# A change to a kernel

A Trainium2 kernel in raw Bass. Each change is traced through the code before it is run; then its result is given, and at the end why.

## The inputs

From the reference program:

~~~python
D_MODEL = 2048
BATCH = 1
SEQ = 1024
DEPTH = 1
D_MIX = D_MODEL
D_ATT = D_MIX // 2
ATT_HEAD_DIM = 128
ATT_HEADS = D_ATT // ATT_HEAD_DIM
ROT_DIM = ATT_HEAD_DIM // 4
ROPE_THETA = 500000.0
DILATED_PATTERNS = ((128, 1), (512, 4), (2048, 16))
D_MLSTM = D_MIX - D_ATT
M_HEADS = 4
M_V_DIM = D_MLSTM // M_HEADS
M_QK_DIM = M_V_DIM // 2
M_CHUNK = 64
N_GATES = 4
SPLITS = (D_ATT, D_ATT, D_ATT, D_ATT,
          M_HEADS * M_QK_DIM, M_HEADS * M_QK_DIM,
          D_MLSTM, D_MLSTM, D_MLSTM,
          N_GATES * M_HEADS)
D_IN = sum(SPLITS)
NORM_EPS = 1e-6
NEG = -1e30
kernel_name = "hybrid_dilated_attn_mlstm_encoder"
_drawn_inputs = setup_inputs
def setup_inputs(seed: int = 0) -> dict:
    key = jax.random.key(seed)
    ks = jax.random.split(key, 12)
    f32 = jnp.float32
    x = jax.random.normal(ks[0], (BATCH, SEQ, D_MODEL), f32)
    norm_w = 1.0 + 0.02 * jax.random.normal(ks[1], (DEPTH, D_MODEL), f32)
    w_in = jax.random.normal(ks[2], (DEPTH, D_MODEL, D_IN), f32) * (D_MODEL ** -0.5)
    i_bias = 0.1 * jax.random.normal(ks[3], (DEPTH, 2, M_HEADS), f32)
    f_bias = jnp.linspace(3.0, 6.0, M_HEADS, dtype=f32)[None, None, :] \
        + 0.1 * jax.random.normal(ks[4], (DEPTH, 2, M_HEADS), f32)
    b_gates = jnp.stack([i_bias[:, 0], f_bias[:, 0], i_bias[:, 1], f_bias[:, 1]], axis=1)
    b_gates = b_gates.reshape(DEPTH, N_GATES * M_HEADS)
    q_norm_w = 1.0 + 0.02 * jax.random.normal(ks[5], (DEPTH, ATT_HEAD_DIM), f32)
    k_norm_w = 1.0 + 0.02 * jax.random.normal(ks[6], (DEPTH, ATT_HEAD_DIM), f32)
    m_norm_w = 1.0 + 0.02 * jax.random.normal(ks[7], (DEPTH, D_MLSTM), f32)
    w_out = jax.random.normal(ks[8], (DEPTH, D_MIX, D_MODEL), f32) * (D_MIX ** -0.5)
    return {"x": x, "norm_w": norm_w, "w_in": w_in, "b_gates": b_gates,
            "q_norm_w": q_norm_w, "k_norm_w": k_norm_w, "m_norm_w": m_norm_w,
            "w_out": w_out}
def setup_inputs(seed=0):
    import zlib
    import numpy as np
    out = dict(_drawn_inputs(seed))
    spreads = {}
    factors = {'norm_w': 3.893, 'q_norm_w': 8.0, 'k_norm_w': 8.0, 'm_norm_w': 8.0}
    for name, (base, spread) in spreads.items():
        noise = np.random.default_rng([zlib.crc32(name.encode()), seed]).standard_normal(out[name].shape)
        drawn = base * np.exp(spread * noise) if base else spread * noise
        out[name] = jnp.asarray(drawn.astype(out[name].dtype))
    for name, factor in factors.items():
        out[name] = (out[name] * factor).astype(out[name].dtype)
    return out
~~~

## The kernel

This version passes the check below. Parts that the changes do not touch are left out, as marked.

~~~python
from contextlib import ExitStack
import numpy as np
import concourse.bass as bass
from concourse import mybir
F32 = mybir.dt.float32
F32R = mybir.dt.float32r
ALU = mybir.AluOpType
ACT = mybir.ActivationFunctionType
P = 128
D_MODEL = 2048
SEQ = 1024
KT = D_MODEL // P
HALF = 512
TB = SEQ // P
PIECES = 4
KP = KT // PIECES
BLOCK = KP * P
ATT_HEADS = 8
ROT = 32
M_HEADS = 4
M_PAIRS = 4 * M_HEADS
A_PAIRS = 2 * ATT_HEADS
IN_TILES = 2 * (M_PAIRS + A_PAIRS)
O_TILES = D_MODEL // P
EPS = 1e-6
NEG = -1e30
V1 = 258
MV = 257
STEPS = 2 * TB
CLASSES = 4
EDGE = 16
KEYS = 4 * P + CLASSES * EDGE + P
MASK_A = (2 * CLASSES - 1) * P
MASK_B = KEYS - 4 * P
PRODUCTS = 7
GROUPS = ([(p, 0) for p in range(M_PAIRS)]
# ... lines 37 to 39 left out
NG = len(GROUPS)
STAGE = (0, M_PAIRS, NG - A_PAIRS)
M_FINAL = [[GROUPS.index((4 * j + i, 1)) for i in range(4)] for j in range(M_HEADS)]
A_FINAL = [[GROUPS.index((M_PAIRS + 2 * h + i, 0)) for i in range(2)] for h in range(ATT_HEADS)]
IN_UNITS = PRODUCTS * NG
O_UNITS = 2 * 4 * O_TILES
UNITS = IN_UNITS + O_UNITS
BLOCKS = IN_UNITS + O_UNITS // 2
O_HALVES = 4 * O_TILES
GATE_STREAM = 8
M_START = [PRODUCTS * M_FINAL[j][0] for j in range(M_HEADS)]
A_START = [357 + 18 * h for h in range(ATT_HEADS)]
BUILD_AT = [None] + [PRODUCTS * (g - 1) for g in STAGE[1:]]
Y_AT = IN_UNITS - 6
Y_SPLIT = {-4: (0,), -3: (1,), -2: (2, 3), -1: (4, 5), 0: (6,), 1: (7,), 10: (8,), 13: (9,), 16: (10,), 19: (11,),
# ... lines 55 to 57 left out
O_SLOT = (1, 0, 3, 4, 2)
W_BASE = (NG, NG // 2, NG // 2, NG, NG)
def accumulated(g):
    return g >= STAGE[2] or (g >= STAGE[1] and GROUPS[g][0] < M_PAIRS)
def stores_of(x, g, added):
    step = 2 if x < X3 else 1
    return sum(accumulated(i) == added for i in range(g, -1, -step))
LAST_STORE = (NG - 2, NG - 1, NG - 2, NG - 1, NG - 1, NG - 1)
PLAIN = [stores_of(x, LAST_STORE[x], False) for x in range(6)]
def t_made(n, b):
    return (4 if n < 2 else 1) + b
KEPT = (1, 3, 4, 5)
def chunk_of(n):
    return n if n < TB else STEPS - 1 - n
def prepared_in(u):
    if u + 2 < IN_UNITS:
        return u + 2
    v = u + 2 - IN_UNITS
    return IN_UNITS + v // 2 if v % 2 == 0 and v < O_UNITS else None
def last_unit_of(block):
    return block if block < IN_UNITS else IN_UNITS + 2 * (block - IN_UNITS) + 1
def build_program(nc, xT, w_all, w_gates, vecs, norm_cols, m_cols, att_mask, rope, eye, tri, fin, part, y_dram, t_dram, eps_dram, rows_dram, rs_dram,
                  rot_dram, outT):
    with ExitStack() as ctx:
        def sb(name, shape, dt=F32):
            return ctx.enter_context(nc.sbuf_tensor(name, shape, dt))
        def sem(name):
            return ctx.enter_context(nc.semaphore(name))
        def next_offset():
            return (nc.sbuf_base + 31) // 32 * 32
# ... lines 88 to 96 left out
        A_FL = 12288
# ... lines 98 to 125 left out
        def view(at, n):
            return arena[:, at:at + n]
        def tiles(at):
            return view(at, KP * HALF).rearrange("p (k s) -> p k s", k=KP)
# ... lines 130 to 150 left out
        a_q, a_k = view(2048, 1024), view(3072, 1024)
        prob = view(4096, 2 * KEYS).rearrange("p (i k) -> p i k", i=2)
        pT = view(5504, 6 * 256).rearrange("p (b q) -> p b q", b=6)
        turn = [view(4096, 512), view(4608, 512)]
        v_at = view(5504, 1024)
        eps_rows, qk_rs = tri_m[:, 0, :], tri_m[:, 1, :]
# ... lines 157 to 166 left out
        def y_ring(k):
            return y_raw[k % 4 // 2][:, k % 2, :]
        def y_part(k, early, late):
            if k < 12:
                slot = 1 + k // 2
                return early[:, slot, 2 * (k % 2):2 * (k % 2) + 2, :].rearrange("p i s -> p (i s)")
            return late[:, k - 12, :]
        ps = ctx.enter_context(nc.psum_tensor("ps", [P, 8, HALF], F32))
        psS = ps[:, 4:6, :].rearrange("p b k -> p (b k)")
        def by_class(row):
            return row.rearrange("p (r n) -> p r n", r=CLASSES)
        def to_class(row):
            return row.rearrange("p (n r) -> p r n", r=CLASSES)
        def flat(b):
            return ps[:, b:b + 2, :].rearrange("p b k -> p (b k)")
# ... lines 182 to 187 left out
        ev_d = sem("ev_d")
# ... lines 189 to 249 left out
        a_sq = sem("a_sq")
        a_ss = sem("a_ss")
        a_arg = sem("a_arg")
        a_rms = sem("a_rms")
        a_rs = sem("a_rs")
        rs_out = sem("rs_out")
        bc_in = [sem(f"bc_in{i}") for i in range(2)]
        turn_in = [sem(f"turn_in{i}") for i in range(2)]
        rot_out = [sem(f"rot_out{i}") for i in range(2)]
        a_rot = sem("a_rot")
# ... lines 260 to 271 left out
        a_p = sem("a_p")
        a_t = sem("a_t")
        a_ta = sem("a_ta")
        a_td = sem("a_td")
# ... lines 276 to 284 left out
        def stored(eng, x, g):
            eng.wait_ge((xa if accumulated(g) else xs)[x], 16 * stores_of(x, g, accumulated(g)))
        def tile_done(eng, g, i):
            stored(eng, X4 if i == 0 else X3, g)
            stored(eng, (X2 if i == 0 else X1) + g % 2, g)
        def fin_tile(g, i):
            return fin[2 * GROUPS[g][0] + i].rearrange("h p s -> p h s")
        def halves(row):
            return row.rearrange("p (h s) -> p h s", h=2)
        def store_c11(eng, g, sems, **how):
            eng.wait_ge(ev_a, 2 * g + 2)
            eng.dma_start(fin[2 * GROUPS[g][0], 0], xt[:, X4, :], **how).then_inc(sems[X4], 16)
        def store_c22(eng, g, sems, **how):
            eng.wait_ge(ev_d, 5 * g + 3)
            eng.dma_start(fin[2 * GROUPS[g][0] + 1, 1], xt[:, X3, :], **how).then_inc(sems[X3], 16)
        def store_c21(eng, g, sems, **how):
            eng.wait_ge(ev_d, 5 * g + 4)
            eng.dma_start(fin[2 * GROUPS[g][0] + 1, 0], xt[:, X1 + g % 2, :], **how).then_inc(sems[X1 + g % 2], 16)
        def store_c12(eng, g, sems, **how):
            eng.wait_ge(ev_d, 5 * g + 5)
            eng.dma_start(fin[2 * GROUPS[g][0], 1], xt[:, X2 + g % 2, :], **how).then_inc(sems[X2 + g % 2], 16)
        def out_stored(eng, e):
            eng.wait_ge(xs[e % 6], 16 * (PLAIN[e % 6] + e // 6 + 1))
        @block.sync
        def _(sp):
            def weights(g, i, k, slot):
                p, kh = GROUPS[g]
                sp.dma_start(w_raw[:, slot, :], w_all[(2 * p + i) * PIECES + 2 * kh + k]).then_inc(w_in[slot], 16)
            def x_block(b, blk, kt):
                at = 8 * (b % 2) + 4 * (blk in (B21, B22)) + kt
                half = int(blk in (B12, B22))
                sp.dma_start(stage[blk][:, kt, :], xT[at][:, half * HALF:(half + 1) * HALF]
                             ).then_inc(b11_in[kt] if blk == B11 else b_in[blk], 16)
# ... lines 318 to 330 left out
            def plain_stores(g, n):
                if n == 0 and g >= 1 and not accumulated(g - 1):
                    store_c21(sp, g - 1, xs)
                if n == 1 and g >= 1 and not accumulated(g - 1):
                    store_c12(sp, g - 1, xs)
                if n == 4 and not accumulated(g):
                    store_c11(sp, g, xs)
                if n == 6 and not accumulated(g):
                    store_c22(sp, g, xs)
            def gate_loads(u):
                r, odd = divmod(u - GATE_STREAM + 3, 2)
                if u == 6:
                    sp.wait_ge(tl_done[1], t_made(1, 0))
                    sp.dma_start(g_raw, w_gates).then_inc(gw_in, 16)
                if odd == 0 and 0 <= r < KT:
                    if r == 0:
                        sp.wait_ge(tl_done[4], t_made(4, 0))
                    if r >= 2:
                        sp.wait_ge(xg_sum, r - 1)
                    sp.dma_start(x_ring[:, r % 2, :], xT[r]).then_inc(xg_in[r % 2], 16)
            def gate_stores(u):
                if u == 48:
                    sp.wait_ge(x_cols, 7)
                    sp.dma_start(eps_dram, spread1[0:2 * TB, 0, :]).then_inc(rows_out, 16)
                if u == 66:
                    sp.wait_ge(g_dve, GD_ROWS)
                    for k in range(4):
                        sp.dma_start(rows_dram[k], rows[32 * k:32 * k + M_HEADS, :]).then_inc(rows_out, 16)
            def flat_t(t, n):
                return t[:, n].rearrange("p k s -> p (k s)").bitcast(F32)
            def t_stores(u):
                i, rest = divmod(u - 16, 8)
                if rest in (0, 4) and 0 <= i < len(KEPT):
                    n = KEPT[i]
                    sp.wait_ge(tl_done[n], t_made(n, 0))
                    sp.dma_start(t_dram[i, rest // 4], flat_t((t_hi, t_lo)[rest // 4], n)).then_inc(t_out, 16)
            def t_loads(u):
                off = u - BUILD_AT[2]
                if off - 2 in KEPT:
                    n = off - 2
                    i = KEPT.index(n)
                    sp.wait_ge(prod, PRODUCTS * (STAGE[2] - 1) + n + 1)
                    for part_, t in enumerate((t_hi, t_lo)):
                        sp.dma_start(flat_t(t, n), t_dram[i, part_]).then_inc(t_in[i], 16)
            def build_loads(b, off):
# ... lines 376 to 389 left out
            def mlstm_loads(j, at):
                g = M_FINAL[j]
                n, odd = divmod(at - 18, 2)
                if odd == 0 and 0 <= n < STEPS:
# ... lines 394 to 396 left out
                    else:
                        sp.wait_ge(rows_out, 80)
                        sp.wait_ge(tl_done[1], t_made(1, 1))
                    sp.dma_start(spread[n % 2], rows_dram[d::2, j, c * P:(c + 1) * P].unsqueeze(0)
                                 .to_broadcast([P, 2, P])).then_inc(spread_in[n % 2], 16)
                if at == 10:
                    if j > 0:
                        sp.wait_ge(m_g, 2 * j)
                    else:
                        sp.wait_ge(tl_done[3], t_made(3, 1))
                    tile_done(sp, g[0], 0)
                    sp.dma_start(halves(vst[0]), fin_tile(g[0], 0)).then_inc(v_in[0], 16)
                    tile_done(sp, g[0], 1)
                    sp.dma_start(halves(vst[1]), fin_tile(g[0], 1)).then_inc(v_in[1], 16)
                if at == 18:
                    if j > 0:
                        sp.wait_ge(m_x, 16 * j)
                        sp.wait_ge(m_ops, 16 * j)
                    else:
                        sp.wait_ge(tl_done[1], t_made(1, 1))
                    tile_done(sp, g[1], 0)
                    sp.dma_start(halves(kT), fin_tile(g[1], 0)).then_inc(k_in, 16)
                    tile_done(sp, g[1], 1)
                    sp.dma_start(halves(qT), fin_tile(g[1], 1)).then_inc(q_in, 16)
                if at == 25:
                    if j > 0:
                        sp.wait_ge(m_out, 16 * j)
                    else:
                        sp.wait_ge(tl_done[4], t_made(4, 1))
                    for e in range(2):
                        tile_done(sp, g[2], e)
                        sp.dma_start(halves(gate[:, e * SEQ:(e + 1) * SEQ]), fin_tile(g[2], e)).then_inc(o_in[e], 16)
                if at == 32:
                    sp.wait_ge(m_vtr, 2 * j + 2)
                    for e in range(2):
                        tile_done(sp, g[3], e)
                        sp.dma_start(halves(vst[e]), fin_tile(g[3], e)).then_inc(v_in[e], 16)
                if at == 61:
                    sp.wait_ge(m_y, 2 * j + 2)
                    sp.dma_start(y_dram[2 * j:2 * j + 2].rearrange("e p t -> p e t"),
                                 gate.rearrange("p (e t) -> p e t", e=2)).then_inc(m_out, 16)
            def attention_loads(h, at):
                g = A_FINAL[h]
                if at == -4:
                    if h == 0:
                        sp.wait_ge(tl_done[0], t_made(0, 2))
                        sp.wait_ge(tl_done[2], t_made(2, 2))
                        sp.wait_ge(tl_done[6], t_made(6, 2))
                        sp.wait_ge(m_out, 16 * M_HEADS)
                        sp.wait_ge(m_t, 16 * M_HEADS)
                        sp.dma_start(eps_rows[0:2 * TB], eps_dram).then_inc(rows_out, 16)
                        sp.dma_start(view(7040, MASK_A + 8 * MASK_B), att_mask).then_inc(a_mask, 16)
                        sp.dma_start(view(11776, 512).rearrange("p (i n) -> p i n", i=2),
                                     rope.rearrange("i p n -> p i n")).then_inc(a_mask, 16)
                    else:
                        sp.wait_ge(a_rope, 2 * h)
                    tile_done(sp, g[0], 1)
                    sp.dma_start(halves(raw_a), fin_tile(g[0], 1)).then_inc(q_raw, 16)
                    tile_done(sp, g[1], 0)
                    sp.dma_start(halves(raw_b), fin_tile(g[1], 0)).then_inc(k_raw, 16)
                if at == 2:
                    if h > 0:
                        sp.wait_ge(a_t, 16 * h)
                    for i, to in enumerate(turn):
                        src = fin[2 * GROUPS[g[i]][0] + 1 - i]
                        for k in range(2):
                            sp.dma_start(to[k * 2 * ROT:(k + 1) * 2 * ROT, 0:256],
                                         src[k, 0:ROT].rearrange("r (q n) -> (r q) n", q=2)).then_inc(turn_in[i], 16)
                if at == 3:
                    sp.wait_ge(a_rs, h + 1)
                    for i in range(2):
                        sp.dma_start(rs_dram[h, i].rearrange("r b n -> b r n"),
                                     qk_rs[i * TB:(i + 1) * TB].rearrange("p (r n) -> p r n", r=CLASSES)
                                     ).then_inc(rs_out, 16)
                if at in (5, 6):
                    i = at - 5
                    sp.wait_ge(rs_out, 32 * (h + 1))
                    sp.wait_ge(a_ss, h + 1)
                    sp.dma_start((a_q, a_k)[i], rs_dram[h, i].rearrange("r b n -> (r b n)").unsqueeze(0)
                                 .to_broadcast([P, SEQ])).then_inc(bc_in[i], 16)
                if at == 4:
                    if h > 0:
                        sp.wait_ge(a_pv, 4 * h)
                    tile_done(sp, g[0], 0)
                    sp.dma_start(halves(v_at), fin_tile(g[0], 0)).then_inc(v_raw, 16)
                if at == 6:
                    if h > 0:
                        sp.wait_ge(a_out, 16 * h)
                    tile_done(sp, g[1], 1)
                    sp.dma_start(halves(ystage), fin_tile(g[1], 1)).then_inc(z_raw, 16)
                if at == 22:
                    sp.wait_ge(a_y, 4 * h + 4)
                    sp.dma_start(y_dram[ATT_HEADS + h], ystage).then_inc(a_out, 16)
            def y_load(k):
                if k < 4:
                    sp.wait_ge(prod, PRODUCTS * (NG - 1) + 1)
                else:
                    sp.wait_ge(y_lo, k - 3)
                if k < ATT_HEADS:
                    sp.wait_ge(m_out, 16 * M_HEADS)
                else:
                    sp.wait_ge(a_out, 16 * (k - ATT_HEADS + 1))
                sp.dma_start(y_ring(k), y_dram[k]).then_inc(y_in[k % 4], 16)
            def out_weights(i):
                slot = O_SLOT[i % 5]
                if i < 5:
                    sp.wait_ge(lo_done, IN_UNITS - (9, 4, 4, 4, 2)[i] + 1)
                    sp.wait_ge(s_done, 4 * NG)
                else:
                    sp.wait_ge(lo_done, IN_UNITS + i - 4)
                tile, piece = IN_TILES + i % (2 * O_TILES) // 2, 2 * (i // (2 * O_TILES)) + i % 2
                sp.dma_start(w_raw[:, slot, :], w_all[tile * PIECES + piece]).then_inc(w_in[slot], 16)
            def residual(e):
                if e < 3:
                    sp.wait_ge(lo_done, IN_UNITS)
                    sp.wait_ge(s_done, 4 * NG)
                else:
                    sp.wait_ge(o_done, e - 2)
                if e < O_HALVES // 2:
                    src = xT[e // 2][:, e % 2 * HALF:(e % 2 + 1) * HALF]
                else:
                    out_stored(sp, e - O_HALVES // 2)
                    src = part[e - O_HALVES // 2]
                sp.dma_start(s_tmp[:, e % 3, :], src).then_inc(r_in[e % 3], 16)
            def out_store(e):
                sp.wait_ge(o_done, e + 1)
                if e < O_HALVES // 2:
                    dst = part[e]
                else:
                    f = e - O_HALVES // 2
                    dst = outT[f // 2][:, f % 2 * HALF:(f % 2 + 1) * HALF]
                sp.dma_start(dst, xt[:, e % 6, :]).then_inc(xs[e % 6], 16)
# ... lines 529 to 605 left out
        def _(pe):
# ... lines 607 to 665 left out
            def on_all_partitions(out, column):
                return nc.tensor.transpose(out, column.to_broadcast([P, P]), ident[:])
            def gates_and_norm(u):
                r, odd = divmod(u - GATE_STREAM - 1, 2)
# ... lines 670 to 700 left out
            def m_value_transposes(j, half):
                pe.wait_ge(v_in[half], 16 * (2 * j + 1))
                if half == 1:
                    pe.wait_ge(m_v, 2 * j + 1)
                elif j > 0:
                    pe.wait_ge(m_y, 2 * j)
                else:
                    pe.wait_ge(g_dve, 1)
                for b in range(TB):
                    t = nc.tensor.transpose(flat(2)[:, b * P:(b + 1) * P], vst[half][:, b * P:(b + 1) * P], ident[:])
                t.then_inc(m_vtr, 1)
# ... lines 712 to 743 left out
            def m_output_transposes(j, e):
                pe.wait_ge(m_hn, 8 * j + 8)
                pe.wait_ge(m_v, 2 * j + 2)
                if e == 1:
                    pe.wait_ge(m_y, 2 * j + 1)
                for b in range(TB):
                    t = nc.tensor.transpose(flat(2)[:, b * P:(b + 1) * P],
                                            hbuf[:, b * 256 + e * P:b * 256 + (e + 1) * P], ident[:])
                t.then_inc(m_htr, 1)
            def mlstm_pe(j, at):
                if at in (12, 14):
                    m_value_transposes(j, (at - 12) // 2)
                n, odd = divmod(at - 20, 2)
                if odd == 0:
                    if 1 <= n <= STEPS:
                        step_products(j, n - 1)
                    if 0 <= n < STEPS:
                        step_inputs(j, n)
                if at in (57, 59):
                    m_output_transposes(j, (at - 57) // 2)
            def square_sums(h):
# ... lines 765 to 771 left out
                for r in range(2 * TB):
                    src = (a_q, a_k)[r // TB][:, r % TB * P:(r % TB + 1) * P]
                    mm = nc.tensor.matmul(ps[0:2 * TB, 4, 0:P], pick[:, 2 * TB - 1 - r:4 * TB - 1 - r], src,
                                          start=r == 0, stop=r == 2 * TB - 1)
                mm.then_inc(a_ss, 1)
            def value_transposes(h):
                pe.wait_ge(a_vs, h + 1)
# ... lines 779 to 809 left out
            def prob_transposes(g, i):
# ... lines 811 to 817 left out
                for b in range(4):
                    t = nc.tensor.transpose(ps[:, 2, b * P:(b + 1) * P], prob[:, i % 2, b * P:(b + 1) * P], ident[:])
                t.then_inc(a_t, 1)
                nc.tensor.transpose(ps[:, 3, 0:P], prob[:, i % 2, KEYS - P:KEYS], ident[:])
                nc.tensor.transpose(ps[0:CLASSES * EDGE, 3, P:2 * P], prob[:, i % 2, 4 * P:KEYS - P], ident[:]
                                    ).then_inc(a_t, 1)
            def values(g, j):
                h, c = j // 2, 2 * (j % 2)
# ... lines 826 to 837 left out
            def attention_pe(h, at):
                if at == 1:
                    square_sums(h)
                if 0 <= at - 10 < 8:
                    scores(h, at - 10)
                if at == 11:
                    value_transposes(h)
                if 0 <= at - 12 < 8:
                    prob_transposes(h, at - 12)
                if at in (14, 16, 18, 20):
                    values(h, (at - 14) // 2)
# ... lines 849 to 859 left out
        def _(act):
            def weight_hi(b):
                src = block_source(act, b)
                if b >= 3:
                    act.wait_ge(prod, last_unit_of(b - 3) + 1)
                nc.scalar.copy(w_hi[:, b % 3, :], src).then_inc(hi_done, 1)
            def evict(u):
                g, n = divmod(u, PRODUCTS)
                if n == 0:
                    act.wait_ge(prod, u + 1)
                    if g >= 2:
                        stored(act, X1 + g % 2, g - 2)
                    nc.scalar.copy(xt[:, X1 + g % 2, :], ps[:, u % 2, :]).then_inc(ev_a, 1)
                if n == 2:
                    act.wait_ge(prod, u + 1)
                    if g >= 1:
                        stored(act, X4, g - 1)
                    nc.scalar.copy(xt[:, X4, :], ps[:, u % 2, :]).then_inc(ev_a, 1)
            def scale_x(b, blk):
                for kt in range(KP):
                    if blk == B11:
                        act.wait_ge(b11_in[kt], 16 * (b + 1))
                    else:
                        act.wait_ge(b_in[blk], 16 * KP * (b + 1))
                    at = 8 * (b % 2) + 4 * (blk in (B21, B22)) + kt
                    nc.scalar.activation(stage[blk][:, kt, :], stage[blk][:, kt, :], ACT.Copy, scale=ncol[:, at:at + 1]
                                         ).then_inc(pre[blk], 1)
# ... lines 887 to 906 left out
            def build(b, off):
                for blk, at in ((B11, -10), (B12, -9), (B22, -8), (B21, -5)):
                    if off == at and (b, blk) != (2, B12):
                        scale_x(b, blk)
                n = {1: 0, 3: 2, 4: 1, 5: 3, 6: 4, 8: 6, 9: 5}.get(off)
                if n is not None and not (b == 2 and n in KEPT):
                    t_high(b, n)
            def gates_and_norm(u):
# ... lines 915 to 944 left out
                if u == 68:
                    act.wait_ge(g_pe, 1)
                    for d in range(2):
                        src = ps[:, 5, :].rearrange("p (c r) -> p c r", r=64)[:, :, 32 * d:32 * d + M_HEADS]
                        nc.scalar.activation(e_cols[:, :, d, :], src, ACT.Exp, scale=-1.0).then_inc(g_act, 1)
            def m_step(j, n):
                c, d, i = chunk_of(n), n // TB, n % 2
                act.wait_ge(m_t, 16 * j + n + 1)
                if 16 * j + n >= 2:
                    act.wait_ge(m_upd, 16 * j + n - 1)
                nc.scalar.activation(chunkbuf[:, i, 0, :], chunkbuf[:, i, 0, :], ACT.Exp, bias=g_cols[:, c, d, j:j + 1]
                                     ).then_inc(m_w, 1)
                act.wait_ge(m_w, 16 * j + n + 1)
                act.wait_ge(m_x, 16 * j + n + 1)
                end = 0 if d else P - 1
                nc.scalar.activation(chunkbuf[:, i, 3, :], ps[:, 7, 0:P], ACT.Copy,
                                     scale=chunkbuf[:, i, 0, end:end + 1]).then_inc(m_kw, 1)
            def m_square_sums(j, part_):
                for c in range(4 * part_, 4 * part_ + 4):
                    if c == 0:
                        act.wait_ge(m_h, 16 * j + 16)
                    nc.scalar.activation(chunkbuf[:, 0, 0:2, :].rearrange("p k t -> p (k t)"),
                                         hbuf[:, c * 256:(c + 1) * 256], ACT.Square,
                                         accum_out=m_sq[:, c:c + 1]).then_inc(m_ss, 1)
                    act.wait_ge(m_ss, 8 * j + c + 1)
                if part_ == 1:
                    nc.scalar.activation(m_rt[:], m_sq[:], ACT.Sqrt, bias=vec[:, 7:8], scale=1.0 / 256
                                         ).then_inc(m_rms, 1)
# ... lines 973 to 987 left out
            def exponentials(g, i):
                act.wait_ge(a_m, 16 * g + 2 * i + 2)
                nc.scalar.activation(prob[:, i % 2, 0:KEYS], prob[:, i % 2, 0:KEYS], ACT.Exp,
                                     bias=mins[:, i % 2:i % 2 + 1], scale=-1.0,
                                     accum_out=sums[:, i % 2:i % 2 + 1]).then_inc(a_e, 1)
            def normalised(g, i):
                act.wait_ge(a_r, 8 * g + i + 1)
                nc.scalar.activation(prob[:, i % 2, 0:KEYS], prob[:, i % 2, 0:KEYS], ACT.Copy,
                                     scale=sums[:, 2 + i % 2:3 + i % 2]).then_inc(a_p, 1)
            def take_probs(g, i):
                act.wait_ge(a_t, 16 * g + 2 * i + 1)
                if i % 2 == 0 and i > 0:
                    act.wait_ge(a_pv, 4 * g + i // 2)
                nc.scalar.copy(pT[:, 0:4, (i % 2) * P:(i % 2 + 1) * P], ps[:, 2, :].rearrange("p (b q) -> p b q", q=P)
                               ).then_inc(a_ta, 1)
            def attention_act(h, at):
                if at == 0:
                    if h > 0:
                        act.wait_ge(a_s, 8 * h)
                    act.wait_ge(q_raw, 16 * (h + 1))
                    nc.scalar.activation(a_q, raw_a, ACT.Square).then_inc(a_sq, 1)
                    act.wait_ge(k_raw, 16 * (h + 1))
                    nc.scalar.activation(a_k, raw_b, ACT.Square).then_inc(a_sq, 1)
                if at == 2:
                    act.wait_ge(a_arg, h + 1)
                    nc.scalar.activation(qk_rs[0:2 * TB], qk_rs[0:2 * TB], ACT.Sqrt).then_inc(a_rms, 1)
                if at == 12:
                    act.wait_ge(a_vtr, 3 * h + 1)
# ... lines 1016 to 1022 left out
            def softmax_act(h, at):
                if 0 <= at - 12 < 8:
                    normalised(h, at - 12)
                if 0 <= at - 13 < 8:
                    take_probs(h, at - 13)
                if 0 <= at - 11 < 8:
                    exponentials(h, at - 11)
            def y_high(k):
                act.wait_ge(y_in[k % 4], 16 * (k // 4 + 1))
                if k < 12:
                    act.wait_ge(prod, PRODUCTS * (NG - 1) + 2 + k // 2)
                if k == 12:
                    act.wait_ge(a_pv, 4 * ATT_HEADS)
                    act.wait_ge(a_s, 8 * ATT_HEADS)
                nc.scalar.copy(y_part(k, t_hi, y_late_hi), y_ring(k)).then_inc(y_hi, 1)
# ... lines 1038 to 1072 left out
        def _(dve):
# ... lines 1074 to 1080 left out
            def weight_lo(b):
                src = block_source(dve, b)
                dve.wait_ge(hi_done, b + 1)
                nc.vector.tensor_tensor(w_lo[:, b % 3, :], src, w_hi[:, b % 3, :].bitcast(F32), ALU.subtract
                                        ).then_inc(lo_done, 1)
# ... lines 1086 to 1110 left out
            def s_one(g):
                dve.wait_ge(w_in[0], 16 * (g + 1))
                dve.wait_ge(w_in[1 + g % 2], 16 * (g // 2 + 1))
                if g >= 1:
                    dve.wait_ge(lo_done, 7 * (g - 1) + 5)
                    dve.wait_ge(s_done, 4 * (g - 1) + 2)
                nc.vector.tensor_tensor(s_tmp[:, 0, :], w_raw[:, 0, :], w_raw[:, 1 + g % 2, :], ALU.add
                                        ).then_inc(s_done, 1)
            def s_two(g):
                dve.wait_ge(w_in[3], 16 * (g + 1))
                if g >= 1:
                    dve.wait_ge(lo_done, 7 * (g - 1) + 2)
                dve.wait_ge(s_done, 4 * g + 1)
                nc.vector.tensor_tensor(s_tmp[:, 1, :], s_tmp[:, 0, :], w_raw[:, 3, :], ALU.subtract
                                        ).then_inc(s_done, 1)
            def s_three(g):
                if g >= 1:
                    dve.wait_ge(lo_done, 7 * (g - 1) + 7)
                nc.vector.tensor_tensor(s_tmp[:, 2, :], w_raw[:, 3, :], w_raw[:, 0, :], ALU.subtract
                                        ).then_inc(s_done, 1)
            def s_four(g):
                dve.wait_ge(w_in[4], 16 * (g + 1))
                dve.wait_ge(lo_done, 7 * g + 4)
                dve.wait_ge(s_done, 4 * g + 2)
                nc.vector.tensor_tensor(s_tmp[:, 2, :], w_raw[:, 4, :], s_tmp[:, 1, :], ALU.subtract
                                        ).then_inc(s_done, 1)
            def t_one(b, kt):
                dve.wait_ge(pre[B11], 4 * b + kt + 1)
                dve.wait_ge(pre[B12], 4 * b + kt + 1)
                nc.vector.tensor_tensor(t1_at[:, kt, :], stage[B12][:, kt, :], stage[B11][:, kt, :], ALU.subtract
                                        ).then_inc(t1_done, 1)
            def t_two(b, kt):
                dve.wait_ge(pre[B22], 4 * b + kt + 1)
                dve.wait_ge(t1_done, 4 * b + kt + 1)
                nc.vector.tensor_tensor(t2_at[:, kt, :], stage[B22][:, kt, :], t1_at[:, kt, :], ALU.subtract
                                        ).then_inc(t2_done, 1)
            def t_three(b, kt):
                dve.wait_ge(t1_done, 4 * b + kt + 1)
                dve.wait_ge(pre[B22], 4 * b + kt + 1)
                nc.vector.tensor_tensor(stage[B12][:, kt, :], stage[B22][:, kt, :], stage[B12][:, kt, :], ALU.subtract
                                        ).then_inc(t3_done, 1)
            def t_four(b, kt):
                dve.wait_ge(tl_done[2], t_made(2, b))
                dve.wait_ge(t2_done, 4 * b + kt + 1)
                nc.vector.tensor_tensor(stage[B21][:, kt, :], stage[B21][:, kt, :], t2_at[:, kt, :], ALU.subtract
                                        ).then_inc(t4_done, 1)
            def t_low(b, n):
                dve.wait_ge(th_done[n], t_made(n, b))
                if n == 1:
                    dve.wait_ge(t2_done, 4 * b + 4)
                if n == 4:
                    dve.wait_ge(t1_done, 4 * b + 4)
                if b == 1 and n in KEPT:
                    dve.wait_ge(t_out, 32 * len(KEPT))
                nc.vector.tensor_tensor(t_lo[:, n], t_src[n], t_hi[:, n].bitcast(F32), ALU.subtract
                                        ).then_inc(tl_done[n], 1)
            def build(b, off):
                if b == 1:
                    build_sums(off)
                n = {1: 0, 3: 2, 4: 1, 5: 3, 6: 4, 8: 6, 9: 5}.get(off)
                if n is not None and not (b == 2 and n in KEPT):
                    t_low(b, n)
# ... lines 1173 to 1186 left out
            def g_step(ins):
                ins.then_inc(g_dve, 1)
                count[0] += 1
                dve.wait_ge(g_dve, count[0])
            def gates_and_norm(u):
                raw, li, f, m, t, wi = gr
                if u == 7:
# ... lines 1194 to 1196 left out
                    nc.vector.tensor_tensor(to[:, :, M_HEADS:2 * M_HEADS], dup[:, :, 0:M_HEADS],
                                            to[:, :, 0:M_HEADS].bitcast(F32), ALU.subtract).then_inc(gw_split, 1)
                r, odd = divmod(u - GATE_STREAM, 2)
                if odd == 0 and 0 <= r < KT:
# ... lines 1201 to 1293 left out
            def m_values(j, half):
                dve.wait_ge(m_vtr, 2 * j + half + 1)
                if j > 0:
                    dve.wait_ge(m_upd, 16 * j)
                nc.vector.tensor_tensor(v1[:, :, half * P:(half + 1) * P], flat(2).rearrange("p (c d) -> p c d", d=P),
                                        rsrk[:].unsqueeze(2).to_broadcast([P, TB, P]), ALU.mult).then_inc(m_v, 1)
            def m_mask(j, n):
                d, i = n // TB, n % 2
                dve.wait_ge(spread_in[i], 16 * (8 * j + n // 2 + 1))
                if 16 * j + n >= 2:
                    dve.wait_ge(m_kw, 16 * j + n - 1)
                    dve.wait_ge(m_num, 16 * j + n - 1)
                    dve.wait_ge(m_ops, 16 * j + n - 1)
                if n == 0 and j > 0:
                    dve.wait_ge(m_rms, j)
                nc.vector.tensor_tensor(chunkbuf[:, i, 0, :], spread[i][:, 0, :], tri_m[:, d, :], ALU.add).then_inc(m_t, 1)
# ... lines 1310 to 1350 left out
            def m_gates(j, e):
                dve.wait_ge(m_act, 4 * j + 3 + e)
                at = gate[:, e * SEQ:(e + 1) * SEQ]
                nc.vector.scalar_tensor_tensor(at, vst[e], mcol[:, 2 * j + e:2 * j + e + 1], at, ALU.mult, ALU.mult
                                               ).then_inc(m_g, 1)
            def m_normalise(j):
                dve.wait_ge(m_rms, j + 1)
                nc.vector.reciprocal(m_iv[:], m_rt[:]).then_inc(m_rs, 1)
                dve.wait_ge(m_rs, j + 1)
                for c in range(TB):
                    nc.vector.tensor_scalar(hbuf[:, c * 256:(c + 1) * 256], hbuf[:, c * 256:(c + 1) * 256],
                                            m_iv[:, c:c + 1], None, ALU.mult).then_inc(m_hn, 1)
            def m_outputs(j, e):
                dve.wait_ge(m_htr, 2 * j + e + 1)
                if e == 0:
                    dve.wait_ge(m_g, 2 * j + 2)
                at = gate[:, e * SEQ:(e + 1) * SEQ]
                nc.vector.tensor_tensor(at, flat(2), at, ALU.mult).then_inc(m_y, 1)
            def mlstm_dve(j, at):
                if at == 12 and j == 0:
                    dve.wait_ge(tl_done[6], t_made(6, 1))
                    dve.wait_ge(x_cols, 5)
                    nc.vector.tensor_copy(v1[:, :, 256:258], rk[:].unsqueeze(2).to_broadcast([P, TB, 2])).then_inc(prep, 1)
                if at in (13, 15):
                    m_values(j, (at - 13) // 2)
# ... lines 1376 to 1398 left out
            def rotate(h, i):
                to = turn[i]
                at = 8 * h + 4 * i
                dve.wait_ge(turn_in[i], 32 * (h + 1))
                if h == 0 and i == 0:
                    dve.wait_ge(a_mask, 32)
                nc.vector.memset(spare[:, 0:1], 0.0)
                nc.vector.stream_shuffle(to[:, 256:512], to[:, 0:256], mask=[r ^ 2 for r in range(ROT)]
                                         ).then_inc(a_rot, 1)
                dve.wait_ge(a_rot, at + 1)
                nc.vector.scalar_tensor_tensor(to[:, 0:256], to[:, 0:256], vec[:, 3 + 2 * i:4 + 2 * i], cos4,
                                               ALU.mult, ALU.mult).then_inc(a_rot, 1)
                nc.vector.scalar_tensor_tensor(to[:, 256:512], to[:, 256:512], vec[:, 4 + 2 * i:5 + 2 * i], sin4,
                                               ALU.mult, ALU.mult).then_inc(a_rot, 1)
                dve.wait_ge(a_rot, at + 3)
                nc.vector.tensor_tensor(to[:, 0:256], to[:, 0:256], to[:, 256:512], ALU.add).then_inc(a_rot, 1)
            def normed(h, i):
                raw, out, w = (raw_a, a_q, scaled_w) if i == 0 else (raw_b, a_k, vec[:, 1:2])
                dve.wait_ge(turned[i], 16 * (h + 1))
                dve.wait_ge(bc_in[i], 16 * (h + 1))
                nc.vector.scalar_tensor_tensor(by_class(out), to_class(raw), w, by_class(out),
                                               ALU.mult, ALU.mult).then_inc(a_rope, 1)
            def masked(g, i):
                h, c = divmod(i, CLASSES)
                dve.wait_ge(a_s, 8 * g + i + 1)
                if i >= 2:
                    dve.wait_ge(a_t, 16 * g + 2 * i - 2)
                if g == 0 and i == 0:
                    dve.wait_ge(a_mask, 32)
                nc.vector.memset(spare[:, 0:1], 0.0)
                at = P * (CLASSES - 1 - c)
                nc.vector.tensor_tensor_reduce(prob[:, i % 2, 0:4 * P], psS[:, 0:4 * P], mask_a[:, at:at + 4 * P], 1.0,
                                               -3 * NEG, ALU.add, ALU.min, mins[:, 2 + i % 2:3 + i % 2]
# ... lines 1432 to 1437 left out
            def reciprocal(g, i):
                dve.wait_ge(a_e, 8 * g + i + 1)
                nc.vector.reciprocal(sums[:, 2 + i % 2:3 + i % 2], sums[:, i % 2:i % 2 + 1]).then_inc(a_r, 1)
            def take_probs(g, i):
                dve.wait_ge(a_t, 16 * g + 2 * i + 2)
                if i % 2 == 0 and i > 0:
                    dve.wait_ge(a_pv, 4 * g + i // 2)
                nc.vector.tensor_copy(pT[:, 4:6, (i % 2) * P:(i % 2 + 1) * P],
                                      ps[:, 3, 0:256].rearrange("p (b q) -> p b q", q=P)).then_inc(a_td, 1)
            def softmax_dve(h, at):
                if 0 <= at - 12 < 8:
                    reciprocal(h, at - 12)
                if 0 <= at - 11 < 8:
                    masked(h, at - 11)
                if 0 <= at - 13 < 8:
                    take_probs(h, at - 13)
            def attention_dve(h, at):
# ... lines 1455 to 1462 left out
                if at == 2:
                    dve.wait_ge(a_ss, h + 1)
                    if h > 0:
                        dve.wait_ge(rs_out, 32 * h)
                    if h == 0:
                        dve.wait_ge(rows_out, 96)
                    nc.vector.scalar_tensor_tensor(by_class(qk_rs[0:2 * TB]), to_class(ps[0:2 * TB, 4, 0:P]), 1.0 / P,
                                                   to_class(eps_rows[0:2 * TB]), ALU.mult, ALU.add).then_inc(a_arg, 1)
                if at == 3:
                    dve.wait_ge(a_rms, h + 1)
                    nc.vector.reciprocal(qk_rs[0:2 * TB], qk_rs[0:2 * TB]).then_inc(a_rs, 1)
                if at in (15, 17, 19, 21):
                    j = (at - 15) // 2
# ... lines 1476 to 1484 left out
                if at == 12:
# ... lines 1486 to 1488 left out
                    dve.wait_ge(a_vtr, 3 * h + 3)
                    nc.vector.tensor_copy(vedge[0:CLASSES * EDGE],
                                          ps[0:CLASSES * EDGE, 6, 0:256].rearrange("p (h d) -> p h d", d=P)
                                          ).then_inc(a_vd, 1)
            def y_low(k):
                dve.wait_ge(y_hi, k + 1)
                nc.vector.tensor_tensor(y_part(k, t_lo, y_late_lo), y_ring(k), y_part(k, t_hi, y_late_hi).bitcast(F32),
                                        ALU.subtract).then_inc(y_lo, 1)
            def output(e):
                dve.wait_ge(prod, IN_UNITS + e // 2 * 4 + 2 + e % 2 + 1)
                dve.wait_ge(r_in[e % 3], 16 * (e // 3 + 1))
                if e < 6:
                    stored(dve, e, LAST_STORE[e])
                else:
                    out_stored(dve, e - 6)
                nc.vector.tensor_tensor(xt[:, e % 6, :], ps[:, e % 2, :], s_tmp[:, e % 3, :], ALU.add
                                        ).then_inc(o_done, 1)
# ... lines 1506 to 1552 left out
                for k in Y_SPLIT.get(v, ()):
                    y_low(k)
                if u < IN_UNITS:
                    g, n = divmod(u, PRODUCTS)
                    if n == 2:
                        s_four(g)
                    if g + 1 < NG:
                        if n == 3:
                            s_one(g + 1)
                        if n == 4:
                            s_two(g + 1)
                        if n == 6:
                            s_three(g + 1)
            output(O_HALVES - 1)
        @block.gpsimd
        def _(pool):
            def t_three(b, kt):
                pool.wait_ge(t1_done, 4 * b + kt + 1)
                pool.wait_ge(pre[B22], 4 * b + kt + 1)
                nc.gpsimd.tensor_tensor(stage[B12][:, kt, :], stage[B22][:, kt, :], stage[B12][:, kt, :], ALU.subtract
                                        ).then_inc(t3_done, 1)
            def t_four(b, kt):
                pool.wait_ge(tl_done[2], t_made(2, b))
                pool.wait_ge(t2_done, 4 * b + kt + 1)
                nc.gpsimd.tensor_tensor(stage[B21][:, kt, :], stage[B21][:, kt, :], t2_at[:, kt, :], ALU.subtract
                                        ).then_inc(t4_done, 1)
            def added(g, n):
                if n == 0 and g >= 1 and accumulated(g - 1):
                    store_c21(pool, g - 1, xa, accum_op=ALU.add)
                if n == 1 and g >= 1 and accumulated(g - 1):
                    store_c12(pool, g - 1, xa, accum_op=ALU.add)
                if n == 4 and accumulated(g):
                    store_c11(pool, g, xa, accum_op=ALU.add)
                if n == 6 and accumulated(g):
                    store_c22(pool, g, xa, accum_op=ALU.add)
            def squares(u):
                r, odd = divmod(u - GATE_STREAM - 1, 2)
                if odd == 0 and 0 <= r < KT:
                    pool.wait_ge(xg_sq, r + 1)
                    if r == 0:
                        nc.gpsimd.tensor_copy(sq_acc, x_ring[:, 0, :]).then_inc(xg_sum, 1)
                    else:
                        pool.wait_ge(xg_sum, r)
                        nc.gpsimd.tensor_tensor(sq_acc, sq_acc, x_ring[:, r % 2, :], ALU.add).then_inc(xg_sum, 1)
            def turned_rows(h, at):
                if at in (4, 5):
                    i = at - 4
                    pool.wait_ge(a_rot, 8 * h + 4 * i + 4)
                    pool.dma_start(rot_dram[h, i], turn[i][:, 0:256]).then_inc(rot_out[i], 16)
                if at in (5, 6):
                    i = at - 5
                    pool.wait_ge(rot_out[i], 16 * (h + 1))
                    pool.wait_ge(a_sq, 2 * h + 2)
                    pool.dma_start(halves((raw_a, raw_b)[i][0:ROT]),
                                   rot_dram[h, i].rearrange("(s r q) n -> r s (q n)", s=2, q=2)).then_inc(turned[i], 16)
            for u in range(UNITS):
                if u <= IN_UNITS + 1:
                    g, n = divmod(u, PRODUCTS)
                    added(g, n) if g < NG or n < 2 else None
                for h in range(ATT_HEADS):
                    turned_rows(h, u - A_START[h])
                if u == 0:
                    for kt in range(KP):
                        t_three(0, kt)
                if u == 2:
                    for kt in range(KP):
                        t_four(0, kt)
                squares(u)
GD_SPLIT = 8
GD_INTER = GD_SPLIT + 3 + TB + 2 + TB
GD_ROWS = GD_INTER + 8
GD_COLS = GD_ROWS + 3
TURNED = [i + s * (ROT // 2) for i in range(ROT // 2) for s in range(2)]
def shape_constants():
    pos = np.arange(SEQ, dtype=np.float32)
    inv = (500000.0 ** (-np.arange(0, ROT, 2, dtype=np.float32) / ROT)).astype(np.float32)
    ang = (pos[:, None] * inv[None, :]).astype(np.float32).T
    c, s = np.cos(ang), np.sin(ang)
    rope = np.stack([np.concatenate([c, c]), np.concatenate([-s, s])]).astype(np.float32)
    rope = np.ascontiguousarray(rope[:, TURNED].reshape(2, ROT, 2, 2, SEQ // 4).transpose(0, 2, 1, 3, 4))
    rope = rope.reshape(2, P, SEQ // 4)
    def entry(rel):
        n = np.zeros(rel.shape)
        for window, dil in ((128, 1), (512, 4), (2048, 16)):
            n += (rel % dil == 0) & (np.abs(rel) // dil <= window // (2 * dil))
        return np.where(n > 0, -np.log(np.maximum(n, 1)), -NEG)
    query, place = np.arange(P)[:, None], np.arange(P)[None, :]
    tables = [entry(4 * (place - query) + diff) for diff in range(1 - CLASSES, CLASSES)]
    for half in range(2):
        for own in range(CLASSES):
            edges = np.full((P, EDGE, CLASSES), -NEG)
            for c in range(CLASSES):
                e = place[:, :EDGE] + (P if half == 0 else -EDGE)
                if c != own:
                    edges[:, :, c] = entry(4 * (e - query) + c - own)
            tables.append(edges.reshape(P, EDGE * CLASSES))
            tables.append(entry(4 * (place + (P if half == 0 else -P) - query)))
    table = np.concatenate(tables, axis=1).astype(np.float32)
    s_, t_ = np.arange(P)[:, None], np.arange(P)[None, :]
    tri = np.stack([np.where(s_ <= t_, 0.0, NEG), np.where(s_ >= t_, 0.0, NEG)], axis=1).astype(np.float32)
    return rope, table, np.eye(P, dtype=np.float32), tri
def weight_pieces(w):
    n = w.shape[1] // P
    return w.reshape(PIECES, KP, P, n, P).transpose(3, 0, 2, 1, 4).reshape(n * PIECES, P, KP * P)
def kernel(x, norm_w, w_in, b_gates, q_norm_w, k_norm_w, m_norm_w, w_out):
# ... lines 1658 to 1668 left out
    for at, k in ((0, 0), (64, 1), (32, 2), (96, 3)):
# ... lines 1670 to 1675 left out
    for h in range(ATT_HEADS):
        turned = [P * h + i for i in TURNED + list(range(ROT, P))]
        cols += [va[:, P * h:P * (h + 1)], qa[:, turned], ka[:, turned], za[:, P * h:P * (h + 1)]]
    wo = w_out[0].reshape(2, D_MODEL // 2, D_MODEL)[::-1].reshape(D_MODEL, D_MODEL)
# ... lines 1680 to 1683 left out
    for i, weight in enumerate((q_norm_w[0], k_norm_w[0])):
        vecs[:ROT, i], vecs[ROT:, i] = 1.0, weight[ROT:]
        own, other = weight[TURNED], weight[[(d + ROT // 2) % ROT for d in TURNED]]
        vecs[:, 3 + 2 * i] = _np.tile(_np.repeat(own, 2), 2)
        vecs[:, 4 + 2 * i] = _np.tile(_np.repeat(other, 2), 2)
    arrays = {
        "xT_dram": _np.ascontiguousarray(x[0].T).reshape(KT, P, SEQ),
        "w_all_dram": w_all,
        "w_gates_dram": _np.ascontiguousarray(gates.reshape(KT, P, P).transpose(1, 0, 2)).reshape(P, KT * P),
# ... lines 1693 to 1701 left out
    args = [nc.dram_tensor(n, a.shape, _mybir.dt.float32, kind="ExternalInput").ap() for n, a in arrays.items()]
    fin = nc.dram_tensor("fin_dram", (IN_TILES, 2, P, HALF), _mybir.dt.float32, kind="Internal").ap()
    part = nc.dram_tensor("part_dram", (O_HALVES // 2, P, HALF), _mybir.dt.float32, kind="Internal").ap()
    y_dram = nc.dram_tensor("y_dram", (KT, P, SEQ), _mybir.dt.float32, kind="Internal").ap()
    rs_dram = nc.dram_tensor("rs_dram", (ATT_HEADS, 2, CLASSES, TB, P // CLASSES), _mybir.dt.float32, kind="Internal").ap()
    rot_dram = nc.dram_tensor("rot_dram", (ATT_HEADS, 2, P, 256), _mybir.dt.float32, kind="Internal").ap()
    eps_dram = nc.dram_tensor("eps_dram", (2 * TB, P), _mybir.dt.float32, kind="Internal").ap()
    rows_dram = nc.dram_tensor("rows_dram", (4, M_HEADS, SEQ), _mybir.dt.float32, kind="Internal").ap()
    t_dram = nc.dram_tensor("t_dram", (len(KEPT), 2, P, BLOCK * KP), _mybir.dt.float32, kind="Internal").ap()
    outT = nc.dram_tensor("outT_dram", (O_TILES, P, SEQ), _mybir.dt.float32, kind="ExternalOutput").ap()
    build_program(nc, *args, fin, part, y_dram, t_dram, eps_dram, rows_dram, rs_dram, rot_dram, outT)
    r = _run(nc, [arrays], core_ids=[0])
    return _np.ascontiguousarray(r.results[0]["outT_dram"].reshape(D_MODEL, SEQ).T).reshape(1, SEQ, D_MODEL)
~~~

## The check

Each version is built for the chip and then run in the instruction-level simulator with its race detector on. The run must end, and the outputs must be finite and agree with the reference within bounds. A version can fail by a data race, a semaphore race, a deadlock, NaN or inf, wrong values, a read of memory that it has not written, or a refusal by the build. The simulator fills memory that was never written with NaN and refuses most reads of bytes that still belong to an earlier tile. The race detector takes semaphore waits and drains, with what follows from them, as order. Queue order serves between TensorE's matmuls and transposes, except in the row-tile case below; on another engine it does not order a compute instruction's write after an earlier compute instruction's read, whatever the distance. It also counts as data races, when nothing orders them, two engines on one PSUM bank and 32-partition quadrant, reads included; two matmuls from different row tiles of one tiling mode into one bank and quadrant; and two Pool instructions in which different Q7 cores both read or both write the same 16 partitions, the cores being counted from each operand's start partition. A wait on an engine's compute instruction covers its earlier compute instructions. Most reads of SBUF or PSUM bytes last written under another tensor's name are refused, padding included.

## Change 1, to the kernel above

~~~diff
--- before.py
+++ after.py
@@ -454,26 +454,6 @@
                     sp.dma_start(halves(raw_a), fin_tile(g[0], 1)).then_inc(q_raw, 16)
                     tile_done(sp, g[1], 0)
                     sp.dma_start(halves(raw_b), fin_tile(g[1], 0)).then_inc(k_raw, 16)
-                if at == 2:
-                    if h > 0:
-                        sp.wait_ge(a_t, 16 * h)
-                    for i, to in enumerate(turn):
-                        src = fin[2 * GROUPS[g[i]][0] + 1 - i]
-                        for k in range(2):
-                            sp.dma_start(to[k * 2 * ROT:(k + 1) * 2 * ROT, 0:256],
-                                         src[k, 0:ROT].rearrange("r (q n) -> (r q) n", q=2)).then_inc(turn_in[i], 16)
-                if at == 3:
-                    sp.wait_ge(a_rs, h + 1)
-                    for i in range(2):
-                        sp.dma_start(rs_dram[h, i].rearrange("r b n -> b r n"),
-                                     qk_rs[i * TB:(i + 1) * TB].rearrange("p (r n) -> p r n", r=CLASSES)
-                                     ).then_inc(rs_out, 16)
-                if at in (5, 6):
-                    i = at - 5
-                    sp.wait_ge(rs_out, 32 * (h + 1))
-                    sp.wait_ge(a_ss, h + 1)
-                    sp.dma_start((a_q, a_k)[i], rs_dram[h, i].rearrange("r b n -> (r b n)").unsqueeze(0)
-                                 .to_broadcast([P, SEQ])).then_inc(bc_in[i], 16)
                 if at == 4:
                     if h > 0:
                         sp.wait_ge(a_pv, 4 * h)
@@ -1595,6 +1575,27 @@
                         pool.wait_ge(xg_sum, r)
                         nc.gpsimd.tensor_tensor(sq_acc, sq_acc, x_ring[:, r % 2, :], ALU.add).then_inc(xg_sum, 1)
             def turned_rows(h, at):
+                g = A_FINAL[h]
+                if at == 2:
+                    if h > 0:
+                        pool.wait_ge(a_t, 16 * h)
+                    for i, to in enumerate(turn):
+                        src = fin[2 * GROUPS[g[i]][0] + 1 - i]
+                        for k in range(2):
+                            pool.dma_start(to[k * 2 * ROT:(k + 1) * 2 * ROT, 0:256],
+                                         src[k, 0:ROT].rearrange("r (q n) -> (r q) n", q=2)).then_inc(turn_in[i], 16)
+                if at == 3:
+                    pool.wait_ge(a_rs, h + 1)
+                    for i in range(2):
+                        pool.dma_start(rs_dram[h, i].rearrange("r b n -> b r n"),
+                                     qk_rs[i * TB:(i + 1) * TB].rearrange("p (r n) -> p r n", r=CLASSES)
+                                     ).then_inc(rs_out, 16)
+                if at in (5, 6):
+                    i = at - 5
+                    pool.wait_ge(rs_out, 32 * (h + 1))
+                    pool.wait_ge(a_ss, h + 1)
+                    pool.dma_start((a_q, a_k)[i], rs_dram[h, i].rearrange("r b n -> (r b n)").unsqueeze(0)
+                                 .to_broadcast([P, SEQ])).then_inc(bc_in[i], 16)
                 if at in (4, 5):
                     i = at - 4
                     pool.wait_ge(a_rot, 8 * h + 4 * i + 4)
~~~

### Trace

1. Inventory of the diff.
Hunk 1 removes three blocks from `attention_loads` on SP. `at == 2` is four loads of `fin` rows into `turn[0]`, `turn[1]` (arena 4096..5119), semaphore `turn_in`. `at == 3` is two stores of `qk_rs` to `rs_dram`, semaphore `rs_out`. `at in (5, 6)` is two broadcast loads of `rs_dram` into `a_q`, `a_k`, semaphore `bc_in`.
Hunk 2 puts the same blocks, with the same waits and counts, at the head of `turned_rows` on Pool and adds `g = A_FINAL[h]`. The blocks of `rot_dram` at 4, 5 and 6 follow them.

2. Legality and counts.
The moved transfers are DRAM to SBUF, SBUF to DRAM and a broadcast source, all float32, with no transpose. The Trainium skill restricts the plain DMA transpose to SP and ACT, and none is used here. Per head `turn_in[i]` still gets 2*16 = 32, matching `turn_in[i], 32 * (h + 1)`. `rs_out` gets 32, matching `32 * (h + 1)`; `bc_in[i]` gets 16. All increments of each semaphore moved together, so the totals hold.

3. Can Pool block itself?
Pool runs `added(g, n)` and then `turned_rows` in each unit. For h = 0, A_START is 357. At u = 360 Pool waits `a_rs` 1, made by DVE at its own at = 3 after ACT's square root at at = 2. Those need `a_ss` from PE at 358 and `rows_out` from SP. The evictions on the way wait for stores of earlier groups, which Pool issued before 360. At u = 362 Pool waits `rs_out`, fed by its own DMAs already issued, then `a_rot` 8 from DVE. For h = 1 at u = 377, `a_t` 16 comes from head 0 at at = 19, that is u = 376. In the printed lines no wait points forward to a later Pool item. Some PE and DVE lines are left out; no cycle shows.

4. The waits that stayed behind.
The moved read is `src = fin[2 * GROUPS[g[i]][0] + 1 - i]`: tile 1 of g[0] for i = 0, tile 0 of g[1] for i = 1, both halves k = 0, 1, rows 0:32. On SP it followed, in the same queue at at = -4, `tile_done(sp, g[0], 1)` and `tile_done(sp, g[1], 0)`. Those waits on `xa` still sit on SP. On Pool for h = 0 the block has no wait at all, since `a_t` is waited only if h > 0. Question: does anything else order Pool at u = 359 after the accumulating stores of those tiles?

5. Which stores.
Part of GROUPS is left out. NG is 64 and STAGE[2] is 48, so with the pairs in order head 0 has groups 48 and 49, consistent with SP's at = -4 at u = 353. Both are accumulated, so Pool stores them. Tile 1 of group 48 is c22 (u = 342) and c21 (u = 343). Tile 0 of group 49 is c11 (n = 4, u = 347) and c12 (n = 1 of g = 50, u = 351). Pool issues the c12 store with `accum_op=ALU.add` to `fin[2 * GROUPS[49][0], 1]`, completion on `xa[X2 + 1]`.

6. What Pool has waited for by u = 359.
At 354: `ev_a` 102. At 356: `ev_d` 253. At 357: `ev_d` 254. At 358: `ev_d` 255. It has no wait on any `xa`. Through `ev_a` 102, ACT's evictions of group 50 are covered. At n = 0 ACT did `stored(act, X1 + g % 2, g - 2)`, which is c21 of group 48; at n = 2 it did `stored(act, X4, g - 1)`, which is c11 of group 49. Those two stores are ordered. c22 of group 48 uses the single slot X3, reused by DVE in group 49; that eviction's wait is in left-out lines.

7. c12 of group 49.
Its slot is X2 + 49 % 2 = X2 + 1. Group 50 uses X2 + 0, so the slot is next reused in group 51, whose c12 store comes at u = 358 + 7 = 365. Reuse therefore gives no order by u = 359. The other waiter is SP's `tile_done(sp, g[1], 0)` at 353; it reaches others by `k_raw`. ACT waits `k_raw` at at = 0 (u = 357), and PE's `square_sums` is at u = 358, DVE's `a_ss` wait at u = 359. Does `ev_d` 255 depend on any of these? It is the eviction of group 50, whose last product is unit 356. PE issues that before `square_sums(0)`, and its weights are prepared about two units ahead, before ACT's at = 0. No printed link runs from `k_raw` to `ev_d` 255.

8. Does the queue help?
Both the accumulating store and the load are now issued from Pool. The Trainium skill, on the DMA engines, says two DMAs through the same engine or queue are not ordered as write then read, and that only the completion semaphore orders them. So the k = 1 load of `turn[1]` reads `fin[2 * GROUPS[49][0], 1, 0:32]` while the c12 add may still be landing: an unordered DRAM write and read.

9. Later heads.
For h = 1, ACT waits `k_raw` 32 at u = 375 and does `normalised(0, 7)` at u = 376. That feeds `a_p`, the last transposes and `a_t` 16, provided `prob_transposes` waits `a_p` in its left-out lines. Pool's `a_t` wait then inherits SP's `tile_done`. The gap is therefore at head 0.

10. Overlays at head 0.
`turn` covers arena 4096..5119. SP's at = -4 also waited for `tl_done[0]`, `[2]`, `[6]`, `m_out` and `m_t`. Third-build DVE work is earlier than `ev_d` 255, so it is covered. Whether `gate`, read by the DMA counted in `m_out`, overlaps is in left-out lines; that stays open.

11. The remaining moved blocks.
`rs_dram` stores wait `a_rs`, and the broadcasts wait `rs_out` and `a_ss`; these name their producers themselves. Overwriting `a_q` is ordered after `square_sums` reads it by `a_ss`. DVE's rewrite of `qk_rs` waits `rs_out` 32*h. These close.

12. Weighing.
No refusal or cycle is found. The fault is the head 0 load of `fin` without `tile_done`, present on every run because no semaphore path exists in the printed lines. Values may well come out right, since the store was issued eight units earlier, but the race detector needs an order. The forecast is a data race in DRAM between the c12 accumulate of group 49 and Pool's load into `turn[1]`. The remaining doubt is an unseen wait in DVE.

Verdict before the run: it fails with a data race (chance of passing: 8 in 100).

### Result

The version failed with a data race.

~~~text
RaceCondition: Single-core race (core 0)
READ(fin_dram) without proper synchronization with prior op WRITE(fin_dram) that updates xa3 to 144, but this READ only waited on xa3 >= 128. Both are SDMA packets (numbered per (queue, engine) ring, over the whole run, in the order their producers registered them): prior is packets on SWDGE queue 0 (qPoolDynamic) engines 0,1,2,3,4,5,6,7,8,9,10,11,12,13,14,15 (#71 on engine 0); current is packets on SWDGE queue 0 (qPoolDynamic) engines 0,1,2,3,4,5,6,7,8,9,10,11,12,13,14,15 (#79 on engine 0): the two DMAs spray these bytes over their engines differently (or the simulator does not know which eng [cut]
Prior Instruction I-22348 :  PL DMACopy wait:S[ev_d]>=250 out=[dt.float32@fin_dram_set+4521984:[[512, 128], [1, 512]]] in=[dt.float32@xt_set+1536:[[3072, 128], [1, 512]]] queue=qPoolDynamic mode=Copy oob_is_err=True cce_op=AluOpType.add single_packet=False ant_dge_precooked=False  update:S[xa3]+=16
Current Instruction I-22360 :  PL DMACopy out=[dt.float32@arena_set+791040:[[12288, 64], [1, 256]]] in=[dt.float32@fin_dram_set+4521984:[[256, 64], [1, 256]]] queue=qPoolDynamic mode=Copy oob_is_err=True cce_op=AluOpType.bypass single_packet=False ant_dge_precooked=False  update:S[turn_in1]+=16
~~~

## Trying a fix

Steps 7 and 8 found it. `ev_d` 250 is 5*49+5, the c12 store of group 49 that brings `xa3` to 144. Offset 4521984 is 69*65536, `fin[34, 1]`, read into `turn[1]`. The later text of the message is cut. Pool needs SP's `tile_done` order; `k_raw` carries it, with `m_out` from step 10.

~~~diff
--- before.py
+++ after.py
@@ -1580,4 +1580,5 @@
                     if h > 0:
                         pool.wait_ge(a_t, 16 * h)
+                    pool.wait_ge(k_raw, 16 * (h + 1))
                     for i, to in enumerate(turn):
                         src = fin[2 * GROUPS[g[i]][0] + 1 - i]
~~~

SP issues the `k_raw` load after both `tile_done` calls and, for head 0, after its overlay waits, so Pool's `turn` loads inherit all of them. The next `k_raw` increment follows `a_rope`, hence Pool's own `bc_in` loads, so the count cannot race. Group 49+2h's last store is issued at 351+14h, before Pool waits at 359+18h, so no cycle shows. What remains is an order hidden in left-out PE or DVE lines, or a later moved transfer. Chance of passing: 78 in 100.

The patched version passed the check.

The pass confirms that a wait on `k_raw` gives Pool the missing order without a cycle; the patched version was not run on a chip. The patch cures the fault, and at head 0 it also orders more than the `fin` reads need: the `turn` loads now wait until the whole `raw_b` load has landed, so that overlap is given up. At the later heads the wait on `a_t` already follows that load, as in step 9, provided that the left-out lines of `prob_transposes` wait for `a_p`. All the moved blocks stay on Pool. The printed lines show no other place to mend.

## Why change 1 failed

The rule comes from the DMA page of the Trainium skill: one queue or engine does not order a read after an earlier DMA's write; the full completion count does. In the passing kernel SP issued the load behind its own `tile_done(sp, g[1], 0)` at `at == -4`, and the change left that wait on SP. A chip could read rows before the addition lands, so the hazard is real there; not run.

The trace in hindsight. Steps 4 to 8 decided it, and they hold. Step 5 rested on the left-out part of `GROUPS`; the block number in the message confirms tile 34, pair 17. Step 7 followed only `k_raw` out of SP and not SP's later loads, partly left out; "only waited on xa3 >= 128" settles that no path existed. The pass of the patched version settles step 3 for the check: no cycle on Pool. It does not settle step 10, since `k_raw` also brings SP's head 0 waits on `tl_done`, `m_out` and `m_t`. The patched version waits for c22 of group 48, step 6, through the same count.

To carry over. When a DMA load is moved to another engine's queue, list the waits that earlier blocks of its old queue made for its source and its destination, and check that the new queue waits for the completion counts, itself or through a count that follows them, even if that queue issued the stores itself.
